# RWKV, window and cross attention, then MLP and convolution blocks

A Trainium2 kernel in Tile, and a series of changes to it. Each change is traced through the code, then its result is given.

The kernel runs its parts as Python generators that `drive` resumes by rank and ready time, so the order of `yield` and `next` is the order in which matmuls are issued under `manual_schedule` on PE. Matmul results go to the pools `psA`, `psB` and `psC`, with 2, 3 and 3 slots, and ScalarE or VectorE move them to SBUF. The RWKV part normalises decay products at the middle of each 128-step chunk, inverts a triangular matrix in F16 by doubling blocks in `inverse`, and computes the solution in `solve` in three passes, the last two of which refine it. Weights and activations of the linear layers are split into a high and a low part and multiplied as three products. Tracked tile accesses order the engines, and a slot passes to a new tile only after all accesses of the old one.

## The inputs

The reference program's inputs, by name, type and shape:

~~~text
x: float32 [1, 512, 1024]
mem: float32 [1, 256, 1024]
positions: int32 [1, 512]
norm_g: float32 [1, 1024]
mem_norm_g: float32 [1, 1024]
w_in: float32 [1, 1024, 7552]
mu_rkv: float32 [1, 3, 512]
mu_wa: float32 [1, 2, 64]
w0: float32 [1, 512]
w2: float32 [1, 64, 512]
a0: float32 [1, 512]
a2: float32 [1, 64, 512]
k_k: float32 [1, 512]
k_a: float32 [1, 512]
r_k: float32 [1, 8, 64]
lnx_g: float32 [1, 512]
lnx_b: float32 [1, 512]
q_norm_g: float32 [1, 64]
k_norm_g: float32 [1, 64]
sinks: float32 [1, 8]
xq_norm_g: float32 [1, 128]
xk_norm_g: float32 [1, 128]
w_mem_kv: float32 [1, 1024, 1024]
w_proj_a: float32 [1, 512, 1024]
w_proj_b: float32 [1, 512, 1024]
w_proj_c: float32 [1, 512, 1024]
w_out: float32 [1, 1024, 1024]
positions_2: int32 [1, 512]
sandwich_gains_2: float32 [2, 4, 1024]
even_w_in_2: float32 [1, 1024, 2208]
even_sc_kernel_2: float32 [1, 3, 512]
even_q_norm_2: float32 [1, 384]
even_w_uq_2: float32 [1, 384, 768]
even_kv_norm_2: float32 [1, 256]
even_w_ukv_2: float32 [1, 256, 1024]
even_w_out_2: float32 [1, 1024, 1024]
odd_w_pw1_2: float32 [1, 1024, 2048]
odd_b_pw1_2: float32 [1, 2048]
odd_w_dw_2: float32 [1, 31, 1024]
odd_b_dw_2: float32 [1, 1024]
odd_ln_g_2: float32 [1, 1024]
odd_ln_b_2: float32 [1, 1024]
odd_w_pw2_2: float32 [1, 1024, 1024]
odd_b_pw2_2: float32 [1, 1024]
mlp_w1_2: float32 [2, 1024, 4096]
mlp_w2_2: float32 [2, 4096, 1024]
~~~

## The kernel

This version passes the check below. Parts that the changes do not touch are left out, as marked.

~~~python
import math
from contextlib import ExitStack
import numpy as np
import concourse.bass as bass
import concourse.tile as tile
from concourse import mybir
F32 = mybir.dt.float32
F32R = mybir.dt.float32r
F16 = mybir.dt.float16
I32 = mybir.dt.int32
U8 = mybir.dt.uint8
AF = mybir.ActivationFunctionType
ALU = mybir.AluOpType
AX = mybir.AxisListType
PS = bass.MemoryType.PSUM
T = 512
C_DEC = float(np.float32(math.exp(-0.5)))
MAGIC = 12582912.0
TWO_PI = 2.0 * math.pi
_VEC = [
    ("norm_g", 8), ("mem_norm_g", 8), ("mu_r", 4), ("mu_k", 4), ("mu_v", 4), ("mu_wa", 1),
    ("w0", 4), ("a0", 4), ("k_k", 4), ("k_a", 4), ("r_k", 4), ("lnx_g", 4), ("lnx_b", 4),
# ... lines 23 to 27 left out
VOFF = {}
# ... lines 29 to 32 left out
NVEC = _o
_ORDER = (["wa"] + [f"{n}{c}" for c in range(4) for n in "krv"] + [f"q{c}" for c in range(5)] + ["sv"]
          + [f"xq{c}" for c in range(4)]
          + [f"{n}{br}{c}" for br in (2, 1, 0) for n, k in (("z", 4), ("g", 8)) for c in range(k)])
WIN = {n: i for i, n in enumerate(_ORDER)}
def _cols(a):
    a = np.asarray(a)
    return a.reshape(-1, 128).T
def _wtile(w, cols=None):
    w = np.asarray(w)
    if cols is not None:
        w = w[:, cols]
    k, n = w.shape
    return w.reshape(k // 128, 128, n // 128, 128).transpose(2, 1, 0, 3).reshape(n // 128, 128, k)
def layout(inp):
    f = {k: np.asarray(v) for k, v in inp.items()}
    A = {}
# ... lines 50 to 105 left out
    def put(name, a):
        a = np.asarray(a)
        v[:, VOFF[name]:VOFF[name] + a.shape[1]] = a
# ... lines 109 to 157 left out
    rel = np.arange(128)[:, None] - np.arange(256)[None, :] + 128
    A["band"] = np.where((rel >= 0) & (rel < 128), np.float32(0), np.float32(-1e30))
    am = np.zeros((128, 2, 128), np.int32)
    am[:, 0] = np.where(i < t, -1, 0)
    am[:, 1] = np.where(i <= t, -1, 0)
    A["am"] = am
    lm = np.zeros((128, 7, 128), np.int32)
    lt = np.zeros((128, 7, 128), np.int32)
    for l in range(7):
        s = 1 << l
        low = ((i // s) % 2 == 1) & ((t // s) == (i // s) - 1)
        lm[:, l] = low
        lt[:, l] = low.T
    A["lm"] = np.ascontiguousarray(np.concatenate([lm, lt, lt[:, :2]], axis=1).reshape(128, 4, 512).transpose(1, 0, 2))
    return A
WLAT = 2.5
CLAT = 1.5
RLAT = 1.9
BLAT = 7.5
HLAT = 2.0
SLAT = 0.0
TLAT = 1.0
DLAT = 0.6
LOP = 2
LOQ = 4
PRIO = [0, 0, 0, 0, 0]
HLO = 2
ILAT = 2.4
JLAT = 2.4
XLAT = 9
KLAT = 1.6
GLAT = 1.1
RSLAT = 1.3
class SquareSum:
    def __init__(self, K, name, acc=None):
        self.K, self.name = K, name
        self.acc = K.half(name + "acc", "sacc", 2) if acc is None else acc
        self.parts = [self.acc]
    def add(self, src, k, sq=None, vec=False):
        nc = self.K.nc
        if k == 0:
            nc.scalar.activation(self.acc, src, AF.Square)
            return
        sq = self.K.half(f"{self.name}sq{k}", "sq") if sq is None else sq
        nc.scalar.activation(sq, src, AF.Square)
        if k < 7:
            (nc.vector if vec else nc.gpsimd).tensor_tensor(self.acc, self.acc, sq, op=ALU.add)
        else:
            self.parts.append(sq)
    def sum(self, ps):
        K = self.K
        for b in range(self.acc.shape[1] // 128):
            for q, t in enumerate(self.parts):
                K.nc.tensor.matmul(ps[:, b:b + 1], t[:, 128 * b:128 * (b + 1)], K.ones[:, 0:1], start=q == 0, stop=q == 1)
class Thread:
    def __init__(self, gen, rank, ready):
        self.gen, self.rank, self.ready, self.done = gen, rank, ready, False
class K:
    def __init__(self, tc, A, out, dbg=None, upto=99):
        self.tc, self.nc, self.A, self.out = tc, tc.nc, A, out
        self.dbg = dbg or {}
        self.upto = upto
        self.wseq = 0
        self.kc = [128 * k for k in range(8)]
        self.now, self.threads = 0.0, []
    def spawn(self, gen, rank):
        th = Thread(gen, rank, self.now)
        self.threads.append(th)
        self.threads.sort(key=lambda q: q.rank)
        return th
    def drive(self, gen):
        self.spawn(gen, 99)
        while self.threads:
            th = next((q for q in self.threads if q.ready <= self.now + 1e-6), None)
            if th is None:
                th = min(self.threads, key=lambda q: q.ready)
                self.now = th.ready
            off = PRIO[min(th.rank, 4)]
            if off:
                with self.tc.high_priority(offset=off):
                    r = next(th.gen, None)
            else:
                r = next(th.gen, None)
            if r is None:
                th.done = True
                self.threads.remove(th)
                continue
            self.now += r[0]
            th.ready = self.now + r[1]
    def until(self, *ths):
        while not all(q.done for q in ths):
            yield 0, 0.2
    def dump(self, name, ap):
        if name in self.dbg:
            self.nc.sync.dma_start(self.dbg[name], ap)
    def v(self, name, j=0, p0=0, p1=128):
        c = VOFF[name] + j
        return self.vec[p0:p1, c:c + 1]
    def g(self, name, dt=F32, shape=None):
        return self.gp.tile(shape or [128, T], dt, name=name, tag="g")
    def hs(self, name, dt=F32R):
        return self.hp.tile([128, T], dt, name=name, tag="h")
    def psum(self, pool, name):
        return {"a": self.psA, "b": self.psB, "c": self.psC}[pool].tile([128, T], F32, name=name, tag="ps" + pool)
    def wload(self, dram, name, width=1024, pool=None, eng=None):
        nc = self.nc
        wp = pool or self.wp
        st = self.wp.tile([128, 1024], F32, name=name + "_f", tag="wf", bufs=2)
# ... lines 266 to 269 left out
        hi = wp.tile([128, 1024], F32R, name=name + "_h", tag="wh")
        lo = wp.tile([128, 1024], F32R, name=name + "_l", tag="wl")
# ... lines 272 to 274 left out
    def split(self, hi, lo, src):
        self.nc.scalar.copy(hi, src)
        self.nc.vector.tensor_sub(lo, src, hi.bitcast(F32))
    def mms(self, ps, seq, cost):
        for q, (a, b, st, sp) in enumerate(seq):
            self.nc.tensor.matmul(ps, a, b, start=st, stop=sp)
            if q % 8 == 7:
                yield 8 * cost, 0
        yield len(seq) % 8 * cost, 0
    def lin(self, ps, w, cols, acts, sl=slice(0, T)):
        hi, lo = w
        n = len(cols)
        e = n - 1 if n > 4 else n
        seq = [(hi, 0, k) for k in range(e)] + [(hi, 1, k) for k in range(e)] + [(lo, 0, k) for k in range(e)]
        seq += [q for k in range(e, n) for q in ((hi, 0, k), (hi, 1, k), (lo, 0, k))]
        yield from self.mms(ps, [(wt[:, cols[k]:cols[k] + 128], acts[k][part][:, sl], q == 0, q == len(seq) - 1)
                                 for q, (wt, part, k) in enumerate(seq)], 0.108 * (1 if sl.stop - sl.start <= 256 else 2))
    def lin2(self, pss, ws, cols, acts, sl):
        n = len(cols)
        for k in range(n):
            for ps, (hi, lo) in zip(pss, ws):
                c = slice(cols[k], cols[k] + 128)
                for q, (w, part) in enumerate(((hi, 0), (hi, 1), (lo, 0))):
                    self.nc.tensor.matmul(ps, w[:, c], acts[k][part][:, sl], start=k == q == 0, stop=k == n - 1 and q == 2)
            yield 0.65, 0
    def linT(self, ps, acts, tsl, w, cols, width=512, first=True, last=True):
        hi, lo = w
        n = len(cols)
        seq = [(hi, 0, k) for k in range(n)] + [(hi, 1, k) for k in range(n)] + [(lo, 0, k) for k in range(n)]
        yield from self.mms(ps, [(acts[k][part][:, tsl], wt[:, cols[k]:cols[k] + width], first and q == 0, last and q == len(seq) - 1)
                                 for q, (wt, part, k) in enumerate(seq)], 0.216)
    def rsqrt(self, ss, n, scale, eps, name, vmin=None, key=""):
        nc, sp = self.nc, self.sp
        v = (self.rp if key else sp).tile([128, 8 if key else 40], F32, name=name + "_v", tag="rv" + key)[:, :n]
        t = (self.rp if key else sp).tile([128, 8 if key else 40], F32, name=name + "_t", tag="rt" + key)[:, :n]
        y = (self.rp if key else sp).tile([128, 8 if key else 40], F32, name=name + "_y", tag="ry" + key)[:, :n]
        if vmin is None:
            nc.vector.tensor_scalar(v, ss, scale, eps, ALU.mult, ALU.add)
        else:
            nc.vector.tensor_scalar(v, ss, vmin, None, ALU.max)
        nc.vector.tensor_scalar(y.bitcast(I32), v.bitcast(I32), -0.5, float(0x5F3759DF), ALU.mult, ALU.add)
        if vmin is None:
            nc.vector.tensor_scalar(v, ss, -0.5 * scale, -0.5 * eps, ALU.mult, ALU.add)
        else:
            nc.vector.tensor_scalar(v, ss, vmin, -0.5, ALU.max, ALU.mult)
# ... lines 320 to 329 left out
    def colsum(self, ps, src, cols=1, rhs=None, start=True, stop=True):
        rhs = self.ones[:, 0:1] if rhs is None else rhs
        for b in range(src.shape[1] // 128):
            self.nc.tensor.matmul(ps[:, cols * b:cols * (b + 1)], src[:, 128 * b:128 * (b + 1)], rhs, start=start, stop=stop)
    def rows(self, ps, y, b0=0, nb=4):
        for b in range(nb):
            self.nc.tensor.matmul(ps[:, 128 * b:128 * (b + 1)], y[:, b0 + b:b0 + b + 1].to_broadcast([128, 128]), self.ident, start=True, stop=True)
    def rows2(self, ps, y, off, step, nb=4):
        for b in range(nb):
            for j in range(2):
                o = off + step * b + j
                self.nc.tensor.matmul(ps[64 * j:64 * j + 64, 128 * b:128 * (b + 1)], y[:, o:o + 1].to_broadcast([128, 64]), self.ident, start=True, stop=True)
    def run(self):
        tc, nc, A = self.tc, self.nc, self.A
        with ExitStack() as es:
            ent = es.enter_context
            self.cp = cp = ent(tc.tile_pool(name="cst", bufs=1))
            self.sp = ent(tc.tile_pool(name="small", bufs=2))
            self.hp = ent(tc.tile_pool(name="hp", bufs=16))
            self.wp = ent(tc.tile_pool(name="wp", bufs=3))
            self.gp = ent(tc.tile_pool(name="gp", bufs=25))
            self.psA = ent(tc.tile_pool(name="psA", bufs=2, space=PS))
            self.psB = ent(tc.tile_pool(name="psB", bufs=3, space=PS))
            self.psC = ent(tc.tile_pool(name="psC", bufs=3, space=PS))
            self.vec = cp.tile([128, NVEC], F32, name="vec")
            nc.scalar.dma_start(self.vec, A["vec"])
            self.cf = cp.tile([128, 4, 128], F32, name="cf")
            nc.scalar.dma_start(self.cf, A["cf"])
            self.ident, self.blk, self.perm, self.ones = (self.cf[:, i] for i in range(4))
            self.hv = cp.tile([128, 48], F32, name="hv")
            with tc.manual_schedule(engines={mybir.EngineType.PE}):
                self.first_block()
                if self.upto >= 4:
                    self.rest()
    def first_block(self):
        tc, nc, A = self.tc, self.nc, self.A
        with ExitStack() as es:
            ent = es.enter_context
            self.rp = rp = ent(tc.tile_pool(name="rp", bufs=2))
            self.am = rp.tile([128, 2, 128], I32, name="am", tag="am", bufs=1)
            self.band = rp.tile([128, 256], F32, name="band", tag="band", bufs=1)
            self.lm = rp.tile([128, 16, 128], U8, name="lm", tag="lm", bufs=1)
            self.id16 = rp.tile([128, 128], F16, name="id16", tag="id16", bufs=1)
            self.drive(self.first_main())
# ... lines 374 to 398 left out
    def rest(self):
        tc = self.tc
        with ExitStack() as es:
            ent = es.enter_context
            self.w1 = ent(tc.tile_pool(name="w1", bufs=5))
            self.ip = ent(tc.tile_pool(name="ip", bufs=3))
            self.dp = ent(tc.tile_pool(name="dp", bufs=1, space=bass.MemoryType.DRAM))
            self.scope = ent(ExitStack())
            self.hidp = self.scope.enter_context(tc.tile_pool(name="hid0", bufs=16))
            self.wqueue, self.wready = self.queue(), []
            self.ahead(8)
            self.drive(self.rest_main())
    def rest_main(self):
        yield from self.w_out()
        yield from self.second_block()
# ... lines 414 to 438 left out
    def mem_kv(self):
# ... lines 440 to 450 left out
        v6 = self.sp.tile([128, 2], F32, name="v6", tag="v6", bufs=1)
        nc.vector.tensor_scalar(v6, mss[:, :2], 1e-6 / 1024, 1e-12, ALU.mult, ALU.add)
        for mb in range(2):
            vt = self.g(f"vm{mb}")
            nc.scalar.activation(vt, pv[mb], AF.Copy, scale=y[:, mb:mb + 1])
            self.vm.append(vt)
            self.dump(f"vm{mb}", vt)
        self.km, sqs = [], []
        kss = self.psum("c", "kss")
        def sums(hd):
            self.colsum(kss[:, 2 * hd:2 * hd + 2], sqs[hd])
        for hd in range(4):
# ... lines 463 to 467 left out
            kt = two[:, hd % 2]
            nc.scalar.activation(kt, ps[:, :256], AF.Copy, scale=self.v("xk_g"))
            sqs.append(self.rt(f"ksq{hd}")[:, :256])
            nc.scalar.activation(sqs[hd], ps[:, :256], AF.Square)
# ... lines 472 to 474 left out
        def rest():
            yield 0, 1.5
            sums(3)
            ka = self.sp.tile([128, 8], F32, name="ka", tag="ka", bufs=1)
# ... lines 479 to 514 left out
    def rt(self, name):
        return self.rp.tile([128, T], F32, name=name, tag="rt", bufs=6)
    def proj(self, name):
        w = self.wload(self.A["w_in"][WIN[name]], "win_" + name, eng=self.nc.gpsimd)
        ps = self.psum("a", "p_" + name)
        yield from self.lin(ps, w, self.kc, self.h)
        return ps
    def shift_mix(self, out, ps, mu, name):
        nc = self.nc
        u = self.rp.tile([128, T + 1], F32, name=name + "_u", tag="u")
        nc.gpsimd.memset(u[:, 0:1], 0.0)
        nc.scalar.copy(u[:, 1:], ps)
        d = self.rt(name + "_d")
        nc.vector.tensor_sub(d, u[:, :T], u[:, 1:])
        nc.vector.scalar_tensor_tensor(out, d, mu, u[:, 1:], ALU.mult, ALU.add)
    def rwkv_in(self):
# ... lines 531 to 536 left out
        self.wa2 = self.rp.tile([128, T], F32, name="wa2", tag="wa2", bufs=1)
        nc.scalar.dma_start(self.wa2, A["wa2"])
        self.wa = self.rp.tile([128, T], F32, name="wa", tag="wa", bufs=1)
# ... lines 540 to 542 left out
    def rwkv(self):
        yield from self.rwkv_front(0)
        for ct in range(4):
            yield from self.rwkv_back(ct)
            yield from self.until(self.rwf)
    def rwkv_front(self, ct):
# ... lines 549 to 553 left out
        def keep(kind, bufs=1):
            return rp.tile([128, T], F32, name=f"{n}_{kind}", tag=kind, bufs=bufs)
# ... lines 556 to 558 left out
        th = rt(n + "th")
        act(th, psd, AF.Tanh, bias=hv[:, ct:ct + 1], scale=0.5)
        w = rt(n + "w")
        act(w, th, AF.Exp, bias=hv[:, 16:17], scale=-0.5 * C_DEC)
        psa = self.psum("b", n + "psa")
        mm(psa, self.wa2[64:128, cs], self.wa[64:128], start=True, stop=True)
        ta = keep("ta")
        act(ta, psa, AF.Tanh, bias=hv[:, 4 + ct:5 + ct], scale=0.5)
        P = rp.tile([128, 4, 129], F32, name=n + "P", tag="P", bufs=1)
        for c in range(4):
            nc.vector.tensor_tensor_scan(P[:, c, 1:129], w[:, 128 * c:128 * c + 128], self.ones, 1.0, ALU.mult, ALU.mult)
        nc.gpsimd.memset(P[:, :, 0:1], 1.0)
        pm = self.sp.tile([128, 16], F32, name=n + "pm", tag="pm")
        nc.vector.tensor_copy(pm[:, 0:4], P[:, :, 64])
        nc.vector.reciprocal(pm[:, 4:8], P[:, :, 64])
        ts(pm[:, 8:12], pm[:, 0:4], 1024.0, None, ALU.mult)
        ts(pm[:, 12:16], pm[:, 4:8], 1.0 / 1024, None, ALU.mult)
        tt(P, P, pm[:, 4:8].rearrange("p (a o) -> p a o", o=1).broadcast_to([128, 4, 129]), op=ALU.mult)
        f = self.sp.tile([128, 4], F32, name=n + "f", tag="f")
        tt(f[:, 0:3], pm[:, 1:4], P[:, 0:3, 128], op=ALU.mult)
        rP = rt(n + "rP")
        nc.vector.reciprocal(rP, P[:, :, 1:129])
# ... lines 581 to 588 left out
        AR = rp.tile([128, 4, 2, 128], F32, name=n + "AR", tag="AR")
        c3 = lambda a: a.rearrange("p (c t) -> p c t", c=4)
        sq = rt(n + "sq")
        act(sq, k, AF.Square, scale=self.v("k_k", ct))
        ss = self.psum("b", n + "ss")
        self.colsum(ss, sq, 2, self.blk[:, 0:128:64])
# ... lines 595 to 599 left out
        stt(kk, k, self.v("k_k", ct), rb, ALU.mult, ALU.mult)
        stt(AR[:, :, 0], c3(kk), -1.0, P[:, :, 0:128], ALU.mult, ALU.mult)
        tt(AR[:, :, 1], c3(r), P[:, :, 1:129], op=ALU.mult)
        yield 0.9, 6
        a = rt(n + "a")
# ... lines 605 to 616 left out
        tt(bv, psb, vv, op=ALU.mult)
        self.rw[ct] = (AR, bh, kh, vv, bv, f, pm)
        yield 0.9, 0.5
    def rwkv_back(self, ct):
# ... lines 621 to 624 left out
        rt = self.rt
        AR, bh, kh, vv, bv, f, pm = self.rw[ct]
        GB, GK, A16 = {}, {}, []
        for cp in range(2):
            for src, dst, kind in ((bh, GB, "gb"), (kh, GK, "gk")):
                pg2 = [self.psum("b", f"{n}{kind}{cp}{j}") for j in range(2)]
                for q in range(2):
                    c = 2 * cp + q
                    for j in range(2):
                        rw = slice(64 * j, 64 * j + 64)
                        mm(pg2[j][:, 256 * q:256 * q + 256], src[rw, 128 * c:128 * c + 128], AR[rw, c].rearrange("p a t -> p (a t)"), start=True, stop=True)
                for j in range(2):
                    gt = rp.tile([128, 2, 2, 128], F32, name=f"{n}{kind}{cp}{j}s", tag=kind, bufs=4)
                    tt(gt.bitcast(I32), pg2[j].rearrange("p (q a t) -> p q a t", q=2, a=2).bitcast(I32),
                       self.am.rearrange("p (o a) t -> p o a t", o=1).broadcast_to([128, 2, 2, 128]), op=ALU.bitwise_and)
                    for q in range(2):
                        dst[2 * cp + q, j] = gt[:, q]
                    dst["t", cp, j] = gt
                yield 0.9, 0.3
            a16 = rp.tile([128, 4, 128], F16, name=f"{n}A16{cp}", tag="a16")
            for j in range(2):
                nc.scalar.copy(a16[:, 2 * j:2 * j + 2], GB["t", cp, j][:, :, 0])
            A16.append(a16)
        tT = []
        for src, kind in ((bh, "bT"), (kh, "kT"), (vv, "vT")):
# ... lines 650 to 652 left out
            t = rp.tile([128, 4, 128], F32, name=f"{n}{kind}s", tag=kind, bufs=1)
# ... lines 654 to 661 left out
        for cp in range(2):
            for lst, kind in ((Zs, "Z"), (Ys, "Y")):
                z = rp.tile([128, 4, 128], F16, name=f"{n}{kind}{cp}", tag=kind)
# ... lines 665 to 667 left out
        SA = [rp.tile([128, 2, 2, 2, 64], F32, name=f"{n}SA{cp}", tag="SA") for cp in range(2)]
        yield from self.until(*[self.spawn(self.solve(f"{n}{cp}", cp, A16[cp], Zs[cp], Ys[cp], GB, GK, AR, vT, SA[cp], pm), 1) for cp in range(2)])
        Sb = []
        for q in range(2):
            S = rp.tile([128, 128], F32, name=f"{n}S{q}", tag=f"S{q}", bufs=1)
            nc.gpsimd.memset(S, 0.0)
            Sb.append(S)
        yT = rp.tile([128, T], F32, name=n + "yT", tag="yT", bufs=1)
        for c in range(4):
            S, Sn = Sb[c % 2], Sb[(c + 1) % 2]
            sa = SA[c // 2][:, c % 2, 1]
            if c:
                pa = self.psum("b", f"{n}SA{c}")[:, :128]
                mm(pa, AR[:, c, 0], S, start=True, stop=True)
                tt(sa, sa, pa.rearrange("p (j v) -> p j v", j=2), op=ALU.add)
                yield 0.22, GLAT
            if c < 3:
# ... lines 685 to 688 left out
                if c:
                    S1 = rp.tile([128, 128], F32, name=f"{n}St{c}", tag="St", bufs=1)
# ... lines 691 to 698 left out
            for j, vs in enumerate(heads):
                if c:
                    mm(po[vs], S[:, vs], AR[:, c, 1], start=True, stop=False)
                mm(po[vs], vT[:, c, vs], GK[c, j][:, 1], start=c == 0, stop=False)
                mm(po[vs], sa[:, j], GB[c, j][:, 1], start=False, stop=True)
            nc.scalar.copy(yT[:, 128 * c:128 * c + 128], po)
            yield 0.6, GLAT - 0.3
        self.dump(f"yT{ct}", yT)
        pm = self.psum("b", n + "mean")
        mm(pm, self.blk, yT, start=True, stop=True)
        stt(yT, pm, -1.0 / 64, yT, ALU.mult, ALU.add)
        sq = rt(n + "lsq")
        act(sq, yT, AF.Square)
        yield 0.9, 1.6
        ss = self.psum("b", n + "lss")
        self.colsum(ss, sq, 2, self.blk[:, 0:128:64])
        y = self.rsqrt(ss[:, :8], 8, 1.0 / 64, 64e-5, n + "lrs", key="b")
        yield 0.1, 2
        rb = self.psum("b", n + "lrb")
        self.rows2(rb, y, 0, 2)
        stt(yT, yT, self.v("lnx_g", ct), rb, ALU.mult, ALU.mult)
        stt(bv, yT, self.v("lnx_b", ct), bv, ALU.add, ALU.add)
        self.yn.append(bv)
        self.dump(f"yn{ct}", bv)
        yield 0.9, 0
    def solve(self, n, cp, a16, Z, Y, GB, GK, AR, vT, SA, pm):
        nc, rp = self.nc, self.rp
        mm = nc.tensor.matmul
        tt = nc.vector.tensor_tensor
        four = lambda name: self.psum("b", name).rearrange("p (j q t) -> p j q t", j=2, q=2)
        heads = [slice(0, 64), slice(64, 128)]
        units = [(j, q, 2 * cp + q) for j in range(2) for q in range(2)]
        pg = self.psum("b", n + "G").rearrange("p (q h j v) -> p q h j v", q=2, h=2, j=2)
        for q in range(2):
            c = 2 * cp + q
            nc.scalar.activation(AR[:, c, 0], AR[:, c, 0], AF.Copy, scale=pm[:, 8 + c:9 + c])
            nc.tensor.transpose(pg[:, q, 0].rearrange("p j v -> p (j v)"), AR[:, 2 * cp + q, 0], self.ident)
        for j, q, c in units:
            mm(pg[:, q, 1, j], GK[c, j][:, 0], vT[:, c, heads[j]], start=True, stop=True)
        for j in range(2):
            nc.scalar.copy(GK["t", cp, j][:, :, 0].rearrange("p q (h v) -> p q h v", h=2), pg[:, :, :, j])
            nc.gpsimd.tensor_tensor(GB["t", cp, j][:, :, 0], GB["t", cp, j][:, :, 0],
                                    self.ident.rearrange("p (o t) -> p o t", o=1).broadcast_to([128, 2, 128]), op=ALU.subtract)
        yield 0.8, 0
        yield from self.inverse(n, a16, Z, Y)
        Y = Y.rearrange("p (j q) t -> p j q t", j=2)
        for it in range(3):
            r16 = rp.tile([128, 2, 2, 128], F16, name=f"{n}r{it}", tag="Tm")
            if it == 0:
                for j in range(2):
                    nc.scalar.copy(r16[:, j], GK["t", cp, j][:, :, 0])
            else:
                pr = four(f"{n}R{it}")
                for j, q, c in units:
                    mm(pr[:, j, q], GB[c, j][:, 0], SA[:, q, :, j], start=True, stop=True)
                for j in range(2):
                    tt(r16[:, j], GK["t", cp, j][:, :, 0], pr[:, j], op=ALU.add)
                yield 0.86, RSLAT
            pd = four(f"{n}D{it}")
            for j, q, c in units:
                mm(pd[:, j, q], Y[:, j, q], r16[:, j, q], start=True, stop=True)
# ... lines 760 to 769 left out
        for q in range(2):
            c = 2 * cp + q
            nc.scalar.activation(AR[:, c, 0], pw[:, q], AF.Copy, scale=pm[:, 12 + c:13 + c])
        yield 0.22, 1.0
    def inverse(self, n, a16, Z, Y):
        nc, rp = self.nc, self.rp
        mm = nc.tensor.matmul
        four = lambda name: self.psum("b", name).rearrange("p (u t) -> p u t", u=4)
        for l in range(7):
            ml = self.lm[:, l].rearrange("p (o t) -> p o t", o=1).broadcast_to([128, 4, 128])
            mt = self.lm[:, 7 + l].rearrange("p (o t) -> p o t", o=1).broadcast_to([128, 4, 128])
            s2 = 1 << l
            pt = four(f"{n}T{l}")
            for u in range(4):
                mm(pt[:, u], a16[:, u], Z[:, u] if l else self.id16, start=True, stop=True)
            if l == 0:
                nc.vector.copy_predicated(Z, ml, pt)
                nc.vector.copy_predicated(Y, mt, a16)
                yield 0.21, ILAT
                continue
            tm = rp.tile([128, 4, 128], F16, name=f"{n}Tm{l}", tag="Tm")
            nc.scalar.copy(tm, pt)
            yield 0.21, JLAT
            todo = []
            if l < 6:
                pz = four(f"{n}PZ{l}")
                for u in range(4):
                    mm(pz[:, u], Y[:, u], tm[:, u], start=True, stop=True)
                todo.append((Z, pz, ml, 0))
                yield 0.21, KLAT
            py = four(f"{n}PY{l}")
            for u in range(4):
                mm(py[:, u], tm[:, u], Y[:, u], start=True, stop=True)
            todo.append((Y, py, mt, 1))
            for out, p3, mask, up in todo:
                if l < 5:
                    nc.vector.copy_predicated(out, mask, p3)
                    continue
                for o in range(0, 128, 2 * s2):
                    hi, lo = slice(o + s2, o + 2 * s2), slice(o, o + s2)
                    rw, cl = (lo, hi) if up else (hi, lo)
                    nc.scalar.copy(out[rw, :, cl], p3[rw, :, cl])
            yield 0.21, ILAT
    def sin_of(self, out, pos, invf, phase, phn):
        nc = self.nc
        ts, stt = nc.vector.tensor_scalar, nc.vector.scalar_tensor_tensor
        ang, q = self.g("ang"), self.g("angq")
        ts(ang, pos, invf, None, ALU.mult)
        ts(q, ang, 1.0 / TWO_PI, phn, ALU.mult, ALU.add)
        ts(q, q, MAGIC, None, ALU.add)
        ts(q, q, MAGIC, None, ALU.subtract)
        c1 = 6.28125
        c2 = float(np.float32(round((TWO_PI - c1) * 2 ** 20) / 2 ** 20))
        c3 = TWO_PI - c1 - c2
        for c in (c1, c2, c3):
            stt(ang, q, -c, ang, ALU.mult, ALU.add)
        if phase is not None:
            ts(ang, ang, phase, None, ALU.add)
        ts(ang, ang, 3.1415925, -3.1415925, ALU.min, ALU.max)
        nc.scalar.activation(out, ang, AF.Sin)
    def load_pos(self, src, name):
        p = self.g(name, dt=I32)
        self.nc.scalar.dma_start(p, src)
        f = self.g(name + "f")
        self.nc.vector.tensor_copy(f, p)
        return f
    def rope_tables(self):
        pos = self.load_pos(self.A["pos"], "pos")
        self.cosb, self.sinb = self.g("cosb"), self.g("sinb")
        self.sin_of(self.sinb, pos, self.v("invf_b"), None, 0.0)
        self.sin_of(self.cosb, pos, self.v("invf_b"), math.pi / 2, 0.25)
    def window_in(self):
# ... lines 842 to 845 left out
        def turn(j, xg, sq):
            self.colsum(ss[:, 8 * j:8 * j + 8], sq, 2, self.blk[:, 0:128:64])
            pr = self.psum("c", f"brot{j}")
            nc.tensor.matmul(pr, self.perm, xg, start=True, stop=True)
            tt(sq, pr, self.sinb, op=ALU.mult)
            tt(xg, xg, self.cosb, op=ALU.mult)
            tt(xg, xg, sq, op=ALU.add)
            yield 1.3, 0
        for j in range(5):
            ps = yield from self.proj(f"q{j}")
            xg = self.g(f"bxg{j}")
            nc.scalar.activation(xg, ps, AF.Copy, scale=self.v("q_g" if j < 4 else "k_g"))
            sq = self.g(f"bsq{j}")
            nc.scalar.activation(sq, ps, AF.Square)
# ... lines 860 to 869 left out
    def window_rest(self, ss, vt):
# ... lines 871 to 873 left out
        self.rq = self.sp.tile([128, 32], F32, name="rq", tag="rq", bufs=1)
# ... lines 875 to 890 left out
    def window(self):
# ... lines 892 to 897 left out
        def soft(nb, jp, gr):
# ... lines 899 to 905 left out
            sm = self.sp.tile([128, 16], F32, name=n + "sm", tag="sm")
# ... lines 907 to 924 left out
        def out(nb, jp, gr, P3):
# ... lines 926 to 936 left out
            PT = self.g(n + "PT")
# ... lines 938 to 961 left out
    def cross_in(self):
# ... lines 963 to 966 left out
        for hd in range(4):
            ps = yield from self.proj(f"xq{hd}")
            xg = self.g(f"c{hd}xg")
            act(xg, ps, AF.Copy, scale=self.v("xq_g"))
            sq = self.g(f"c{hd}sq")
            act(sq, ps, AF.Square)
# ... lines 973 to 978 left out
    def cross_sums(self):
        nc, (ss, sq) = self.nc, self.css
        yield 0, 1.5
        self.colsum(ss[:, 12:16], sq)
        rr = self.rsqrt(ss[:, :16], 16, 1.0 / 128, 1e-6, "crs")
        self.rx = self.sp.tile([128, 16], F32, name="crx", tag="crx", bufs=1)
        nc.vector.tensor_scalar(self.rx, rr, 128 ** -0.5, None, ALU.mult)
        yield 0.3, 0
    def cross(self, after):
# ... lines 988 to 993 left out
        def out(hd, bp, P3):
# ... lines 995 to 999 left out
            PT = self.g(f"{n}PT{bp}")
# ... lines 1001 to 1008 left out
        for hd in range(4):
            n = f"c{hd}"
            for bp in range(2):
# ... lines 1012 to 1016 left out
                sm = self.sp.tile([128, 16], F32, name=f"{n}sm{bp}", tag="sm")
# ... lines 1018 to 1020 left out
                for b in range(2):
                    act(P3[:, b], p3[:, b], AF.Exp, bias=sm[:, b:b + 1], scale=r[:, b:b + 1], accum_out=sm[:, 4 + b:5 + b])
                nc.vector.reciprocal(sm[:, 6:8], sm[:, 4:6])
                for b in range(2):
# ... lines 1025 to 1034 left out
    def merge(self, br, th_y):
# ... lines 1036 to 1038 left out
        for j in range(4):
            ps = yield from self.proj(f"z{br}{j}")
            th = self.g(f"zt{br}{j}")
            act(th, ps, AF.Tanh, scale=0.5)
            stt(th, th, 1.0, ps, ALU.add, ALU.mult)
            ths.append(th)
# ... lines 1045 to 1052 left out
        if br == 2:
            self.mg = [None] * 8
        for cp in range(4):
            ths = []
            for ct in (2 * cp, 2 * cp + 1):
                pg = yield from self.proj(f"g{br}{ct}")
                th = self.g(f"gt{br}{ct}")
                act(th, pg, AF.Tanh, scale=0.5)
                ths.append(th)
            wp = self.wload(self.A["w_pr"][br, cp], f"wpr{br}{cp}", eng=nc.gpsimd)
            for ct, th in zip((2 * cp, 2 * cp + 1), ths):
                pp = self.psum("a", f"pp{br}{ct}")
                yield from self.lin(pp, wp, [512 * (ct % 2) + 128 * k for k in range(4)], pairs)
# ... lines 1066 to 1071 left out
    def queue(self):
        A = self.A
# ... lines 1074 to 1098 left out
    def ahead(self, n=1):
        for _ in range(n):
            d, name = next(self.wqueue, (None, None))
            if d is None:
                return
# ... lines 1104 to 1111 left out
    def take(self):
        return self.wready.pop(0)
# ... lines 1114 to 1137 left out
    def full(self, n, acts, cons, name, first=0):
        for i in range(n):
            ps = self.psum("a", f"{name}p{first + i}")
            yield from self.lin(ps, self.take(), self.kc, acts)
            cons(first + i, ps, slice(0, T))
            self.ahead()
    def tmp(self, name, n=T):
        return self.ip.tile([128, T], F32, name=name, tag="pt", bufs=3)[:, :n]
    def half(self, name, tag, bufs=3):
        return self.ip.tile([128, 256], F32, name=name, tag=tag, bufs=bufs)
    def rstd_rows(self, acc, name, D, eps):
        ss = self.psum("c", name + "ss")
        acc.sum(ss)
        y = self.rsqrt(ss[:, :2], 2, 1.0 / D, eps, name + "rs")
        yield 0.2, RLAT
        rb = self.psum("c", name + "rb")
        self.rows(rb, y, 0, 2)
        return rb[:, :256]
# ... lines 1156 to 1182 left out
    def next_h(self, hf):
        yield from self.until(self.bth[hf])
    def bound(self, hf, *a):
        if hf == 0:
            self.bth = [None, None]
        self.bth[hf] = self.spawn(self.boundary(hf, *a), 1)
    def hid(self, name, dt=F32R, shape=None):
        return self.hidp.tile(shape or [128, T], dt, name=name, tag="hid")
    def w_out(self):
        nc, A = self.nc, self.A
        pairs = []
        for k in range(8):
            hi, lo = self.hid(f"mh{k}"), self.hid(f"ml{k}")
            nc.scalar.activation(hi, self.mg[k], AF.Copy, scale=0.5)
            nc.vector.scalar_tensor_tensor(lo, self.mg[k], 0.5, hi.bitcast(F32), ALU.mult, ALU.subtract)
            pairs.append((hi, lo))
# ... lines 1199 to 1203 left out
        def cons(ct, ps, sl):
            nc.vector.tensor_add(self.x[ct][:, sl], self.x[ct][:, sl], ps)
            if ct == 0:
                self.acc = SquareSum(self, f"n0{sl.start}")
            self.acc.add(self.x[ct][:, sl], ct)
# ... lines 1209 to 1213 left out
    def second_block(self):
# ... lines 1215 to 1217 left out
        self.id4 = self.ip.tile([128, 32], F32, name="id4", tag="id4", bufs=1)
# ... lines 1219 to 1235 left out
    def even(self):
# ... lines 1237 to 1252 left out
        def cons(i, ps, sl):
            n = sl.stop - sl.start
            if i < 5:
                act(lat[i][:, sl], ps, AF.Copy, scale=self.v("uq_g", i) if i < 3 else self.v("ukv_g", i - 3))
                dst = ssq[i // 3][:, sl]
                if i in (0, 3):
# ... lines 1259 to 1287 left out
        rq = self.sp.tile([128, 4], F32, name="erq", tag="erq", bufs=1)
# ... lines 1289 to 1330 left out
        def scores():
            for hd in range(8):
# ... lines 1333 to 1335 left out
                sm = self.sp.tile([128, 16], F32, name=n + "sm", tag="sm")
                P = []
                for b in range(4):
# ... lines 1339 to 1342 left out
                    p = self.g(f"{n}P{b}")
                    act(p, pss, AF.Exp, bias=sm[:, b:b + 1], scale=rq[:, b:b + 1], accum_out=sm[:, 4 + b:5 + b])
                    nc.vector.reciprocal(sm[:, 8 + b:9 + b], sm[:, 4 + b:5 + b])
                    ts(p, p, sm[:, 8 + b:9 + b], None, ALU.mult)
# ... lines 1347 to 1355 left out
                def pv(kb, pts):
                    for jj in range(2):
                        hd = 2 * hp + jj
                        mm(po[64 * jj:64 * jj + 64], vt[kb][:, 64 * hd:64 * hd + 64], pts[jj], start=kb == 0, stop=kb == 3)
# ... lines 1360 to 1389 left out
        def fin(ct, ps, sl):
            nc.scalar.copy(m[ct][:, sl], ps)
            if ct == 0:
                self.acc = SquareSum(self, f"n1{sl.start}")
            self.acc.add(m[ct][:, sl], ct)
# ... lines 1395 to 1408 left out
            def cons(j, ps, sl, hid=hid, g=g):
                t = self.tmp(f"{n}t{g}{j}{sl.start}", sl.stop - sl.start)
                act(t, ps, AF.Relu)
                act(t, t, AF.Square)
                self.split(hid[j][0][:, sl], hid[j][1][:, sl], t)
# ... lines 1414 to 1417 left out
            def fin(ct, ps, sl, g=g):
                if g == 0:
                    nc.scalar.copy(m[ct][:, sl], ps)
                else:
                    nc.vector.tensor_add(m[ct][:, sl], m[ct][:, sl], ps)
                if g == 3:
                    if ct == 0:
                        self.acc = SquareSum(self, f"{n}a{sl.start}")
                    self.acc.add(m[ct][:, sl], ct)
# ... lines 1427 to 1434 left out
    def diagonals(self, i, name, pool):
        nc = self.nc
        o = VOFF["w_dv"] + 32 * i
        w = (pool or self.wp).tile([128, 1024], F32, name=name, tag="wh")
        nc.gpsimd.tensor_tensor(w.rearrange("p (a c) -> p a c", c=32),
                                self.vec[:, o:o + 32].rearrange("p (a o) -> p a o", o=1).broadcast_to([128, 32, 32]),
                                self.id4.rearrange("p (o c) -> p o c", o=1).broadcast_to([128, 32, 32]), op=ALU.mult)
        return w, None
    def odd(self):
# ... lines 1444 to 1449 left out
        op = self.scope.enter_context(self.tc.tile_pool(name="odd", bufs=3))
        L = T + 32
        side, xs = {}, {}
        def cons(i, ps, sl):
            j, kind = divmod(i, 2)
            us = sl if j < 3 else slice(15 + sl.start, 15 + sl.stop)
            if kind == 0:
                if u[j] is None:
                    if j < 3:
                        u[j] = self.g(f"ou{j}")
                    else:
                        u[j] = op.tile([128, L], F32, name=f"ou{j}", tag="ou", bufs=2)
                        nc.gpsimd.memset(u[j][:, 0:15], 0.0)
                        nc.gpsimd.memset(u[j][:, 15 + T:L], 0.0)
                act(u[j][:, us], ps, AF.Identity, bias=self.v("b_pw1", j))
                return
            th = self.tmp(f"oth{j}{sl.start}", sl.stop - sl.start)
            act(th, ps, AF.Tanh, bias=self.hv[:, 28 + j:29 + j], scale=0.5)
            stt(u[j][:, us], th, 1.0, u[j][:, us], ALU.add, ALU.mult)
            if sl.stop == T:
                have.add(j)
                if j >= 3:
                    side[j] = self.dp.tile([128, L], F32, name=f"od{j}", tag=f"od{j}")
                    nc.sync.dma_start(side[j], u[j])
                    fetch(j, 0)
        def fetch(j, hf):
            xl = op.tile([128, 4, 284], F32, name=f"ox{j}{hf}", tag="ox")
            for q in range(4):
                t0 = 256 * hf + q
                nc.sync.dma_start(xl[32 * q:32 * q + 32], side[j][:, t0:t0 + 284].rearrange("(g c) t -> c g t", g=4))
            xs[j, hf] = xl
        def conv_dve(tiles):
            taps = [d + 15 for d in [0, -1, 1] + [d for d in range(-15, 16) if abs(d) > 1]]
            for j in tiles:
                while j not in have:
                    yield 0, 0.4
                sums = [self.psum("b", f"oca{j}{q}") for q in range(2)]
                for q, t in enumerate(taps):
                    o0, o1 = max(0, 15 - t), min(T, T + 15 - t)
                    w, acc, src = self.v("w_dw", 3 * t + j), sums[q % 2], u[j]
                    if q == 0:
                        ts(acc, src, w, self.v("b_dw", j), ALU.mult, ALU.add)
                    elif q == 1:
                        ts(acc[:, 1:], src[:, :T - 1], w, None, ALU.mult)
                        nc.vector.memset(acc[:, 0:1], 0.0)
                    else:
                        stt(acc[:, o0:o1], src[:, o0 + t - 15:o1 + t - 15], w, acc[:, o0:o1], ALU.mult, ALU.add)
                    if q % 4 == 3:
                        yield 0, 4 * DLAT
                cv[j] = self.g(f"ocv{j}")
                nc.scalar.copy(cv[j], sums[0])
                tt(cv[j], sums[1], cv[j], op=ALU.add)
# ... lines 1502 to 1516 left out
        def total(j, hf):
            c = cv[j][:, 256 * hf:256 * hf + 256]
            if j in (2, 7):
                return
            macc[hf].append(c)
            if len(macc[hf]) == 2:
                t = self.half(f"omacc{hf}", "macc", 2)
                nc.gpsimd.tensor_tensor(t, *macc[hf], op=ALU.add)
                msum[hf] = t
            elif len(macc[hf]) > 2:
                nc.gpsimd.tensor_tensor(msum[hf], msum[hf], c, op=ALU.add)
        def norm(hf):
# ... lines 1529 to 1541 left out
            for j in range(8):
                c = cv[j][:, sl]
                stt(c, c, self.v("ln_g", j), rb, ALU.mult, ALU.mult)
                th = self.tmp(f"olt{hf}{j}", 256)
                act(th, c, AF.Tanh, bias=self.hv[:, 36 + j:37 + j], scale=0.5)
                if j % 2:
                    act(c, c, AF.Identity, bias=self.hv[:, 36 + j:37 + j], scale=0.5)
                else:
                    ts(c, c, 0.5, self.hv[:, 36 + j:37 + j], ALU.mult, ALU.add)
# ... lines 1551 to 1582 left out
        def norm_after(hf):
            yield from self.until(*((cd, na) if hf else (cd,)))
            yield from norm(hf)
# ... lines 1586 to 1590 left out
        def before(hf):
            yield from self.until(nb if hf else na)
        def fin(ct, ps, sl):
            act(m[ct][:, sl], ps, AF.Identity, bias=self.v("b_pw2", ct))
            if ct == 0:
                self.acc = SquareSum(self, f"n5{sl.start}")
            self.acc.add(m[ct][:, sl], ct)
# ... lines 1598 to 1601 left out
        self.hidp = self.scope.enter_context(self.tc.tile_pool(name="hid1", bufs=16))
        for ct in range(8):
            self.dump(f"x4{ct}", self.x[ct])
_IN = ["x", "mem", "pos", "pos2", "w_in", "w_mk", "w_mv", "w_pr", "w_out", "wa2", "e_in", "e_uq", "e_uk", "e_uv", "e_out",
       "pw1", "pw2", "m1", "m2", "vec", "cf", "band", "am", "lm"]
def kernel(**inputs):
# ... lines 1608 to 1612 left out
    for name in _IN:
        a = lay[name]
        arrays[f"in_{name}_dram"] = a
        A[name] = nc.dram_tensor(f"in_{name}_dram", a.shape, mybir.dt.from_np(a.dtype), kind="ExternalInput").ap()
    out = nc.dram_tensor("out_0_dram", (8, 128, T), F32, kind="ExternalOutput").ap()
    with tile.TileContext(nc, schedule_with_timeline_sim=True) as tc:
        K(tc, A, out).run()
    r = _run(nc, [arrays], core_ids=[0])
# ... lines 1621 to 1623 left out
~~~

## The check

Each version is built for the chip and then run in the instruction-level simulator with its race detector on. The run must end, and the outputs must be finite and agree with the reference within bounds. A version can fail by a data race (a PSUM bank conflict among them), a semaphore race, a deadlock, NaN or inf, wrong values, a read of memory that it has not written, or a refusal by the build. The simulator fills memory that was never written with NaN and refuses most reads of bytes that still belong to an earlier tile. Tile gives a tile its slot at its first write; tiles of one tag take their slots in the order in which the code first writes them, while other ready work may be reordered; a deadlock over slots is found when the kernel is built.

## Change 1, to the kernel above

~~~diff
--- before.py
+++ after.py
@@ -180,7 +180,6 @@
 DLAT = 0.6
 LOP = 2
 LOQ = 4
-PRIO = [0, 0, 0, 0, 0]
 HLO = 2
 ILAT = 2.4
 JLAT = 2.4
@@ -232,12 +231,7 @@
             if th is None:
                 th = min(self.threads, key=lambda q: q.ready)
                 self.now = th.ready
-            off = PRIO[min(th.rank, 4)]
-            if off:
-                with self.tc.high_priority(offset=off):
-                    r = next(th.gen, None)
-            else:
-                r = next(th.gen, None)
+            r = next(th.gen, None)
             if r is None:
                 th.done = True
                 self.threads.remove(th)
@@ -730,8 +724,6 @@
         units = [(j, q, 2 * cp + q) for j in range(2) for q in range(2)]
         pg = self.psum("b", n + "G").rearrange("p (q h j v) -> p q h j v", q=2, h=2, j=2)
         for q in range(2):
-            c = 2 * cp + q
-            nc.scalar.activation(AR[:, c, 0], AR[:, c, 0], AF.Copy, scale=pm[:, 8 + c:9 + c])
             nc.tensor.transpose(pg[:, q, 0].rearrange("p j v -> p (j v)"), AR[:, 2 * cp + q, 0], self.ident)
         for j, q, c in units:
             mm(pg[:, q, 1, j], GK[c, j][:, 0], vT[:, c, heads[j]], start=True, stop=True)
~~~

The change removes the `PRIO` table and the priority branch in `drive`, and deletes the in-place `nc.scalar.activation` in `solve` that multiplies `AR[:, c, 0]` by `pm[:, 8 + c]` before its transpose. Two things are to be checked: whether `AR[:, c, 0]` enters the transpose at the scale that `r16` and the closing factor `pm[:, 12 + c]` assume, and whether `drive` resumes every thread at an unchanged priority.

`P[:, :, 0:1]` is set to 1.0 and all of `P` is then multiplied by `pm[:, 4:8]`, the reciprocal of the midpoint product M = `P[:, :, 64]`. The first column of `AR[:, c, 0]` is therefore -kk/M. `pm[:, 8 + c]` is 1024·M and `pm[:, 12 + c]` is 1/(1024·M). The deleted activation made that column -1024·kk, which F16 can hold.

Now -kk/M goes through the transpose into `pg`, then into the F32 `GK["t", cp, j]`, and at `it == 0` the `nc.scalar.copy` casts it into `r16`, an F16 tile whose largest finite value is 65504. M is a product of 64 factors `w`, the tanh form of exp(-`C_DEC`·sigmoid), so it can fall to e^-38.8. For |kk| = 1 a mean factor below 0.84 already passes 65504. A strongly decaying channel becomes inf in `r16`, and the `pd` matmul reads it.

The closing factor on `pw` is a second fault, since 1/(1024·M) cancels nothing, but `pw` comes after `r16`. In `drive`, `PRIO` held five zeros, so the plain `next` is the path already taken.

Verdict: it produces NaN or inf.

Result: the version produced NaN or inf.

~~~text
NonfiniteError: r30r0_5243 has 1 nonfinite elements, 0.006103515625%
~~~

## Change 2, to the kernel above

~~~diff
--- before.py
+++ after.py
@@ -182,10 +182,10 @@
 LOQ = 4
 PRIO = [0, 0, 0, 0, 0]
 HLO = 2
-ILAT = 2.4
-JLAT = 2.4
+ILAT = 1.4
+JLAT = 1.1
 XLAT = 9
-KLAT = 1.6
+KLAT = 0.5
 GLAT = 1.1
 RSLAT = 1.3
 class SquareSum:
@@ -232,12 +232,7 @@
             if th is None:
                 th = min(self.threads, key=lambda q: q.ready)
                 self.now = th.ready
-            off = PRIO[min(th.rank, 4)]
-            if off:
-                with self.tc.high_priority(offset=off):
-                    r = next(th.gen, None)
-            else:
-                r = next(th.gen, None)
+            r = next(th.gen, None)
             if r is None:
                 th.done = True
                 self.threads.remove(th)
@@ -1473,7 +1468,8 @@
                     nc.sync.dma_start(side[j], u[j])
                     fetch(j, 0)
         def fetch(j, hf):
-            xl = op.tile([128, 4, 284], F32, name=f"ox{j}{hf}", tag="ox")
+            xl = op.tile([128, 4, 284], F32, name=f"oxl{j}{hf}", tag="oxl")
+            xh = op.tile([128, 4, 284], F32R, name=f"oxh{j}{hf}", tag="oxh")
             for q in range(4):
                 t0 = 256 * hf + q
                 nc.sync.dma_start(xl[32 * q:32 * q + 32], side[j][:, t0:t0 + 284].rearrange("(g c) t -> c g t", g=4))
~~~

The change shortens `ILAT`, `JLAT` and `KLAT`, drops the priority branch in `drive`, and in `fetch` retags `xl` as `oxl` and declares a second tile `xh` with tag `oxh`. Two things are to be checked: whether every tile declared in `fetch` can be given and can release a slot of pool `odd`, and whether the new matmul order leaves no wait cycle over the slots of `psB` and `Tm`.

`fetch` writes only `xl`: four `nc.sync.dma_start` calls fill 32 partitions each, 128 in all, and `xs[j, hf] = xl` publishes that tile alone. `xh` is a local name that is neither written, read nor stored. A slot is given at a tile's first write, so `xh` takes none and owes no release. `xl` has the three slots that `bufs=3` gives tag `oxl`.

Two `solve` threads run, each with one `inverse`. `pt` is read by `copy_predicated` or `nc.scalar.copy(tm, pt)` in the step that writes it; only `pz` crosses a `yield`. In `inverse` the threads thus hold at most two of the three `psB` slots over a yield, and the third serves the running step's `pt` or `py` or a tile of `rwkv_front`. The printed readers of all these tiles are on VectorE or ScalarE and wait for no later matmul.

In `Tm`, each thread has one live tile: `tm` is last read by the `py` matmuls, and `r16`, of the same tag, by the `pd` matmuls, before that thread writes its next one. Two threads fill two slots. These counts hold for every resume order, so 1.4, 1.1 and 0.5 cannot make a slot wait point at a later matmul. `PRIO` holds five zeros, so the dropped branch never entered `tc.high_priority`.

Verdict: it passes the check.

Result: the version passed the check.

## Change 3, to the kernel above

This one passes the check and is taken as given; later changes start from it.

~~~diff
--- before.py
+++ after.py
@@ -180,7 +180,6 @@
 DLAT = 0.6
 LOP = 2
 LOQ = 4
-PRIO = [0, 0, 0, 0, 0]
 HLO = 2
 ILAT = 2.4
 JLAT = 2.4
@@ -232,12 +231,7 @@
             if th is None:
                 th = min(self.threads, key=lambda q: q.ready)
                 self.now = th.ready
-            off = PRIO[min(th.rank, 4)]
-            if off:
-                with self.tc.high_priority(offset=off):
-                    r = next(th.gen, None)
-            else:
-                r = next(th.gen, None)
+            r = next(th.gen, None)
             if r is None:
                 th.done = True
                 self.threads.remove(th)
~~~

## Change 4, on top of change 3

~~~diff
--- before.py
+++ after.py
@@ -790,7 +790,6 @@
                 for u in range(4):
                     mm(pz[:, u], Y[:, u], tm[:, u], start=True, stop=True)
                 todo.append((Z, pz, ml, 0))
-                yield 0.21, KLAT
             py = four(f"{n}PY{l}")
             for u in range(4):
                 mm(py[:, u], tm[:, u], Y[:, u], start=True, stop=True)
@@ -803,7 +802,7 @@
                     hi, lo = slice(o + s2, o + 2 * s2), slice(o, o + s2)
                     rw, cl = (lo, hi) if up else (hi, lo)
                     nc.scalar.copy(out[rw, :, cl], p3[rw, :, cl])
-            yield 0.21, ILAT
+            yield 0.43, ILAT
     def sin_of(self, out, pos, invf, phase, phn):
         nc = self.nc
         ts, stt = nc.vector.tensor_scalar, nc.vector.scalar_tensor_tensor
~~~

The change removes the `yield` between the `pz` and `py` matmuls in `inverse`, so both are issued in one step, and raises the cost in the last `yield` to 0.43. Two things are to be checked: whether `psB` can supply slots for `pt`, `pz` and `py` of all running threads without a wait cycle, and whether both matmul groups read `Y` and `tm` before either is overwritten.

In `inverse`, `pt` is read by `nc.scalar.copy(tm, pt)` before the `JLAT` yield, so it does not cross that yield. The next step writes `py` and, for `l < 6`, `pz`, four matmuls of 128 columns each. That is 512 fp32 per tile, one 2 KiB bank by the Trainium skill's "PSUM — Partial Sum Buffer". Their readers, `copy_predicated` or `nc.scalar.copy` in the `todo` loop, are traced in the same step. No `psB` tile of `inverse` is left pending at a `yield`, so one thread's step needs two of three slots while the other thread's `inverse` holds none. `rwkv_front` takes `psB` tiles too. Its printed readers, like these, run on VectorE or ScalarE and wait for no later matmul, so no circle closes.

Both groups read `Y` and `tm`. The write of `Z` takes `pz` and the write of `Y` takes `py`; both are traced after all eight matmuls, and the tracked read-then-write dependency on `Y` holds its write back. `tm` is not written again: the next level makes a new tile, which can take this slot only after these reads. The cost 0.43 moves `self.now` and so the resume order, on which none of this rests.

Verdict: it passes the check.

Result: the version passed the check.
